# A change to a kernel

A Trainium2 kernel in raw Bass. Each change is traced through the code before it is run; then its result is given, and at the end why.

## The inputs

From the reference program:

~~~python
D_MODEL = 2048
BATCH = 1
SEQ = 256
DEPTH = 1
D_HGRN = D_MODEL // 2
HGRN_HEAD_DIM = 128
HGRN_HEADS = D_HGRN // HGRN_HEAD_DIM
D_CONV = D_MODEL - D_HGRN
D_MIX = D_HGRN + D_CONV
CONV_WIDTH = 3
CHUNK = 64
D_FF = -(-8 * D_MODEL // (3 * 256)) * 256
EPS = 1e-6
SPLIT_SIZES = (D_HGRN, D_HGRN, D_HGRN, D_HGRN, D_HGRN, D_CONV, D_CONV, D_CONV)
D_IN_PROJ = sum(SPLIT_SIZES)
SPLIT_OFFSETS = [int(o) for o in np.cumsum(SPLIT_SIZES)[:-1]]
N_HEADS_MLA = 8
Q_LORA_RANK = 512
KV_LORA_RANK = 512
QK_NOPE_DIM = 128
QK_ROPE_DIM = 64
QK_HEAD_DIM = QK_NOPE_DIM + QK_ROPE_DIM
V_HEAD_DIM = 128
MLA_WIDTH = N_HEADS_MLA * V_HEAD_DIM
N_HEADS_SB = 8
SB_HEAD_DIM = 128
SB_WIDTH = N_HEADS_SB * SB_HEAD_DIM
D_FF_2 = -(-8 * D_MODEL // (3 * 256)) * 256
D_IN = Q_LORA_RANK + KV_LORA_RANK + QK_ROPE_DIM + 3 * SB_WIDTH + 2 * D_MODEL
Q_BLOCK = 128
ROPE_THETA = 10000.0
_drawn_inputs = setup_inputs
def setup_inputs(seed=0):
    out = dict(first_inputs(seed))
    for name, value in second_inputs(seed + 1).items():
        if name != "x":
            out[name + "_2"] = value
    return out
def setup_inputs(seed=0):
    import zlib
    import numpy as np
    out = dict(_drawn_inputs(seed))
    spreads = {}
    factors = {'hgrn_norm_w': 6.934,
     'ffn_norm_w': 4.356,
     'final_norm_w': 2.677,
     'g_norm1_2': 7.138,
     'g_norm2_2': 4.209,
     'g_q_latent_2': 8.0,
     'g_kv_latent_2': 8.0,
     'g_q_head_2': 8.0,
     'g_k_head_2': 8.0}
    for name, (base, spread) in spreads.items():
        noise = np.random.default_rng([zlib.crc32(name.encode()), seed]).standard_normal(out[name].shape)
        drawn = base * np.exp(spread * noise) if base else spread * noise
        out[name] = __import__('jax').numpy.asarray(drawn.astype(out[name].dtype))
    for name, factor in factors.items():
        out[name] = (out[name] * factor).astype(out[name].dtype)
    return out
~~~

## The kernel

This version passes the check below. Parts that the changes do not touch are left out, as marked.

~~~python
from contextlib import ExitStack
import numpy as np
import concourse.bass as bass
from concourse import mybir
F32 = mybir.dt.float32
F32R = mybir.dt.float32r
U8 = mybir.dt.uint8
ALU = mybir.AluOpType
ACT = mybir.ActivationFunctionType
AX_X = mybir.AxisListType.X
ds = bass.ds
P = 128
S = 256
# ... lines 14 to 17 left out
CK = 2
RING = 4
ADA_RING = 2
EPS = 1e-6
DH = 1024
HEADS = DH // P
# ... lines 24 to 44 left out
    before = (r < t).astype(np.float32)
# ... lines 46 to 58 left out
def later(i):
    return not isinstance(i, int) or i > 0
# ... lines 61 to 72 left out
def build_program(nc, a, out):
    V, A, T = nc.vector, nc.scalar, nc.tensor
    with ExitStack() as ctx:
# ... lines 76 to 104 left out
        after = plain[:, P:2 * P]
# ... lines 106 to 120 left out
        with ExitStack() as use:
            sb("ring0_gap", [P, 8256 + 6144], stack=use)
            ada_ring0 = sb("ada_ring0", [P, ADA_RING, CK, NB], stack=use)
# ... lines 124 to 130 left out
            proj = sb("proj", [P, TT, 8256], stack=use)
# ... lines 132 to 214 left out
        ada_used, ada_summed, ada_col, ada_kept = sem("ada_used"), sem("ada_summed"), sem("ada_col"), sem("ada_kept")
# ... lines 216 to 242 left out
        def sp_chunk(sp, c, i, per, src, n=NB):
            if c >= RING or later(i):
                sp.wait_ge(lo_ready, i * per + c - RING + 1)
            sp.dma_start(raw[:, c % RING, :, 0:n], src).then_inc(raw_ready[c % RING], 16)
        def act_chunk(act, c, i, per, n=NB):
            k = c % RING
            act.wait_ge(raw_ready[k], i * (per // RING * 16) + 16 * (c // RING) + 16)
            if c >= RING or later(i):
# ... lines 251 to 272 left out
        def pe_acc_wait(pe, b, i, per):
            if b >= 2 or later(i):
# ... lines 275 to 280 left out
        def sp_pairs(sp, name, n, src, also=None):
# ... lines 282 to 288 left out
        def pe_pair(pe, name, i, at=None, parts=8, kt0=0, feed=None, late=None):
            for m in range(2):
                b = BL[name] + m
                pe_acc_wait(pe, b, i, 2)
                for k in range(parts):
                    if feed and m == 0 and not later(i):
                        feed(k)
                    pe_chunk(pe, CH[name] + parts * m + k, i, 2 * parts, acc[:, b % 2], kt0 + CK * k, k == 0, k == parts - 1,
                             late=late if m + k == 0 and not later(i) else None)
                    if at:
                        at(i, parts * m + k)
        def split_pairs(eng, chunk, name, n, readout, parts=8, at=None, feed=None):
            def pair(i):
                for m in range(2):
                    for k in range(parts):
                        if feed and m == 0 and not later(i):
                            feed(k)
                        chunk(eng, CH[name] + parts * m + k, i, 2 * parts)
                        if k == 1 and readout:
                            if m == 1:
                                readout(i, 0)
                            elif later(i):
# ... lines 311 to 375 left out
        def pe_operand(pe, g0, n, src, only=None):
# ... lines 377 to 399 left out
                cd.done(V.tensor_copy(op_hi[:, kt + kk], stage[:, G % 2, kk]))
                V.tensor_tensor(op_lo[:, kt + kk], stage[:, G % 2, kk], op_hi[:, kt + kk].bitcast(F32),
                                ALU.subtract).then_inc(op_ready if kk == CK - 1 else op_half, 1)
        def dve_operand(dve, cd, g0, n, kt0, only=None):
            for g in range(n) if only is None else only:
                G, kt = g0 + g, kt0 + CK * g
                dve.wait_ge(stage_ready, CK * (G + 1))
                cd.done(V.tensor_copy(op_hi[:, kt:kt + CK], stage[:, G % 2]))
                V.tensor_tensor(op_lo[:, kt:kt + CK], stage[:, G % 2], op_hi[:, kt:kt + CK].bitcast(F32),
                                ALU.subtract).then_inc(op_ready, 1)
        def pe_fed(pe, op, n, src):
            pe_operand(pe, OG[op], n, src, only=range(min(2, n)))
            def feed(k):
                if 0 < k and k + 1 < n:
                    pe_operand(pe, OG[op], n, src, only=[k + 1])
                if k < n:
                    pe.wait_ge(op_ready, OG[op] + k + 1)
            return feed
        s_table = sem("tables_loaded")
        def pe_busy(pe, n, width):
            for _ in range(n):
                T.matmul(aux[:, 0, 0:width], ident, plain[:, 0:width], start=True, stop=True)
        def pe_normed(pe, op, n):
            pe.wait_ge(s_table, 2 * 16)
            pe_busy(pe, 5, NB)
            def operand(g):
                G = OG[op] + g
                pe.wait_ge(stage_ready, CK * (G - 1))
                pe.wait_ge(norm_scaled, TT * (4 * (n - 1) + spread_of(g) + 1))
                for kk in range(CK):
                    for t in range(TT):
                        c = (CK * g + kk) * P
                        dst = tp[:, G % 2, kk * S + t * P:kk * S + (t + 1) * P]
                        ins = T.transpose(dst, xn[:, t, c:c + P], ident)
                ins.then_inc(tp_ready, 1)
            operand(0)
            operand(1)
            pe_busy(pe, 1, NB)
            def feed(k):
                if 0 < k < 7:
                    operand(k + 1)
                if k == 0:
                    pe.wait_ge(op_half, n + 1)
                elif k < 8:
                    pe.wait_ge(op_ready, OG[op] + k + 1)
            return feed
        def act_fed(act, op, n, scale, bias=None):
            return lambda k: act_operand(act, OG[op], n, scale, bias, only=[k]) if k < n else None
        def dve_fed(dve, cd, op, n):
            return lambda k: dve_operand(dve, cd, OG[op], n, 0, only=[k]) if k < n else None
# ... lines 450 to 459 stand in the diff
                sp.wait_ge(ada_used, i * 8 + 8 * n + k - ADA_RING + 1)
            sp.dma_start(ring[:, j], w_ada[k][:, :, ds(i * NB + n * NB, NB)]).then_inc(ada_ready[j], 16)
# ... lines 462 to 468 stand in the diff
                if m == 0:
                    ins = V.tensor_scalar(ada_acc[:], ring[:, j, kk], cact[:, 0:1], None, ALU.mult)
                else:
                    ins = V.scalar_tensor_tensor(out=ada_acc[:], in0=ring[:, j, kk], scalar=cact[:, m:m + 1],
                                                 in1=ada_acc[:], op0=ALU.mult, op1=ALU.add)
                if kk == 0:
                    cd.done(ins)
                else:
                    ins.then_inc(ada_used, 1)
                    dve.wait_ge(ada_used, i * 8 + 8 * n + k + 1)
            if k == 7:
                if n in ADA_PLAIN and not later(i):
                    dve.sem_inc(ada_folded)
                else:
                    dve.wait_ge(ada_kept, i + n) if n or later(i) else None
                    cd.done(V.transpose(aux[:, 1], ada_acc[:]))
                    V.tensor_reduce(ada_part[:], aux[:, 1].rearrange("p (b t) -> p b t", t=32), AX_X, ALU.add).then_inc(ada_folded, 1)
        def pe_ada(pe, n, i):
            pe.wait_ge(ada_folded, i + n + 1)
            if n or later(i):
                pe.wait_ge(ada_kept, i + n)
            if n in ADA_PLAIN and not later(i):
                for f in range(4):
                    mm = T.matmul(aux[:, 1, f:f + 1], ada_acc[:, f * P:(f + 1) * P], ones[:, 0:1], start=True, stop=True)
            else:
                mm = T.matmul(aux[:, 1, 0:16], quarters, ada_part[:], start=True, stop=True)
            mm.then_inc(ada_col, 1)
        def dve_ada_keep(dve, n, i):
            dve.wait_ge(ada_col, i + n + 1)
            c = ds(i * 4 + 4 * n, 4)
            if n in ADA_PLAIN and not later(i):
                V.tensor_tensor(ada[:, c], aux[:, 1, 0:4], bada[:, c], ALU.add).then_inc(ada_kept, 1)
            else:
                sums = aux[:, 1, 0:16].rearrange("p (c r) -> p r c", r=4)
                for r in range(4):
                    q = slice(32 * r, 32 * r + 32)
                    ins = V.tensor_tensor(ada[q, c], sums[q, r], bada[q, c], ALU.add)
                ins.then_inc(ada_kept, 1)
        def dve_ada_at(dve, cd, n, ring, before=True):
            def at(i, k):
                if k == 2 and (n and before or later(i)):
                    dve_ada_keep(dve, n - 1, i)
                if k in ADA_AT:
                    dve_ada(dve, cd, n, i, ADA_AT[k], ring)
            return at
        def pe_ada_at(pe, n, before=True):
            return lambda i, k: pe_ada(pe, n - 1, i) if k == 1 and (n and before or later(i)) else None
        def sp_ada_at(sp, n, ring):
            return lambda i, k: sp_ada(sp, n, i, ADA_AT[k], ring) if k in ADA_AT else None
        s_tr, s_cols, s_cact = sem("setup_transposed"), sem("setup_columns"), sem("setup_c")
# ... lines 519 to 540 left out
        def sp_in1(sp):
            for c in range(4, 32):
                sp_chunk(sp, CH["in1"] + c, 0, 32, in1_src(c // 8, c % 8))
                if c >= 16 and c - 16 in ADA_AT:
                    if ADA_AT[c - 16] == 0:
                        sp.wait_ge(sq_done, TT)
                    sp_ada(sp, A_IN1, 0, ADA_AT[c - 16], ada_ring0)
# ... lines 548 to 625 left out
        def dve_in1(dve, cd):
            for c in range(32):
# ... lines 628 to 645 left out
                if c >= 16 and c - 16 in ADA_AT:
                    if ADA_AT[c - 16] == 0:
                        dve.wait_ge(s_cact, 1)
                    dve_ada(dve, cd, A_IN1, 0, ADA_AT[c - 16], ada_ring0)
                if c == 27:
                    dve_rec_keys(dve, cd, 0)
                if c == 29:
                    dve_rec_gates(dve, cd, 0)
        def pe_in1(pe):
            def operand(g):
                if g == 0:
                    pe.wait_ge(s_first, 16)
                elif g % 2 == 0 or g == 1:
                    pe.wait_ge(s_piece[g // 2], 16)
                pe_operand(pe, OG["h1"], 8, x, only=[g])
            operand(0)
            operand(1)
            for _ in range(4):
                T.matmul(acc[:, 1, 0, 0:P], ident, ident, start=True, stop=True)
            for b in range(4):
                if b >= 2:
                    pe.wait_ge(acc_free[b % 2], 1)
                for k in range(8):
                    if b == 0:
                        if 0 < k < 7:
                            operand(k + 1)
                        if k:
                            pe.wait_ge(op_ready, OG["h1"] + k + 1)
                        else:
                            pe.wait_ge(op_half, 1)
                    pe_chunk(pe, CH["in1"] + 8 * b + k, 0, 32, acc[:, b % 2], CK * k, k == 0, k == 7,
                             late=OG["h1"] + 1 if b + k == 0 else None)
                    if b == 0 and k == 3:
                        pe_columns(pe)
        h_sem = {n: sem("rec_" + n) for n in ("abs", "exp", "ln", "k", "gates", "ones", "kept", "tr", "trq", "x", "e", "d", "s", "a", "o", "var", "root", "blk", "copied", "alone", "y")}
        def PR(c0, g):
            return proj[:, :, ds(g * GW + c0, GW)]
        def zz(g):
            return proj[:, :, DH:3 * DH].rearrange("p t (d n) -> p t d n", d=2)[:, :, :, ds(g * GW, GW)]
        ST = LEVELS + 1
        DVE_KEEPS = 5
        ACT_KEEPS = ST - DVE_KEEPS
        W_AS, W_AP, W_BS, W_BP = (j * 4 * P for j in range(4))
        def strided(ap, first, *dims):
            return bass.AP(ap.tensor, ap.offset + first, [list(ap.ap[0])] + [list(d) for d in dims])
        def two_halves(ap, first, apart, h):
            return strided(ap, first, (apart, 2), (2 * h, 4 * P // (2 * h)), (1, h))
        def two_edges(ap, first, apart, h):
            return strided(ap, first, (apart, 2), (2 * h, 4 * P // (2 * h)), (0, h))
        RC = 24
        def rec_chunk(g, k):
            return CH["in1b"] + RC * g + k
        def sp_rec(sp):
            for g in range(GROUPS):
# ... lines 700 to 707 stand in the diff
                    act.wait_ge(acc_free[p], 1)
                act.wait_ge(s_cols, 4)
            else:
                act.wait_ge(h_sem["gates"], g)
            if g == 2:
                act.wait_ge(h_sem["blk"], 3)
            A.activation(h_g[:], zz(g), ACT.Abs).then_inc(h_sem["abs"], 1)
            act.wait_ge(h_sem["abs"], g + 1)
            A.activation(h_g[:], h_g[:], ACT.Exp, scale=-1.0).then_inc(h_sem["exp"], 1)
            act.wait_ge(h_sem["exp"], g + 1)
            A.activation(h_g[:], h_g[:], ACT.Ln, bias=1.0).then_inc(h_sem["ln"], 1)
        def act_rec_keys(act, g):
            act.wait_ge(h_sem["k"], g * 2 + 1)
            A.activation(h_k[:], h_k[:], ACT.Exp, scale=-1.0).then_inc(h_sem["k"], 1)
        def act_rec_readout(act, n):
            c0, func = REC[n // 3][n % 3]
            act.wait_ge(chunk_used, CH["in1b"] + 8 * (n + 1))
            act_scaled(act, c0, acc[:, 1 if n % 3 == 2 else 0], func).then_inc(h_sem["blk"], 1)
        def act_rec_factors(act, g):
            if g:
                act.wait_ge(h_sem["d"], 2 * ST * g)
            else:
                act.wait_ge(tp_ready, OG["h1"] + 8)
            for d, first in ((0, W_AP), (1, W_BS)):
                act.wait_ge(h_sem["x"], 2 * g + d + 1)
                A.activation(h_w[:, first:first + 4 * P], tp[:, d], ACT.Exp).then_inc(h_sem["e"], 1)
        def act_trq(act, g, j):
            dst = (h_qT[:], h_kT[:, 0], h_kT[:, 1])[j]
            if g:
                act.wait_ge(h_sem["d"], 2 * ST * g)
            act.wait_ge(h_sem["tr"], g * 3 + j + 1)
            A.activation(dst, tp[:, j % 2], ACT.Copy).then_inc(h_sem["trq"], 1)
        def act_keep(act, g, s):
            act.wait_ge(h_sem["s"], g * ST + s + 1)
            if s == LEVELS:
                A.activation(h_c[:], aux[:, s % 2], ACT.Copy).then_inc(h_sem["kept"], 1)
                return
            act.wait_ge(h_sem["a"], (g + 1) * DVE_KEEPS)
            h = 1 << s
            for b in range(P // (2 * h)):
                for r, c in ((2 * b, 2 * b + 1), (2 * b + 1, 2 * b)):
                    rows_, cols_ = slice(r * h, (r + 1) * h), slice(c * h, (c + 1) * h)
                    dst = h_a[rows_].rearrange("p (x n) -> p x n", x=4)[:, :, cols_]
                    ins = A.activation(dst, aux[rows_, s % 2].rearrange("p (x n) -> p x n", x=4)[:, :, cols_], ACT.Copy)
            ins.then_inc(h_sem["kept"], 1)
        def act_rec_root(act, g):
            act.wait_ge(h_sem["var"], g + 1)
            A.activation(small[:, 3, 0:4], small[:, 2, 0:4], ACT.Sqrt).then_inc(h_sem["root"], 1)
        def act_rec(act):
            for g in range(GROUPS):
# ... lines 758 to 829 left out
            V.tensor_tensor(two_halves(qd, h, -h, h), two_halves(h_qT[:], h, -h, h), two_halves(h_w[:], W_AP + h, W_BS - W_AP - h, h),
                            ALU.mult).then_inc(h_sem["d"], 1)
        def dve_widen(dve, cd, s):
            h = 1 << s
            outer = two_halves(h_w[:], W_AS, W_BP - W_AS + h, h)
            cd.done(V.tensor_tensor(outer, outer, two_edges(h_w[:], W_AP + 2 * h - 1, W_BS - W_AP - 2 * h + 1, h), ALU.mult))
            inner = two_halves(h_w[:], W_AP + h, W_BS - W_AP - h, h)
            cd.done(V.tensor_tensor(inner, inner, two_edges(h_w[:], W_AP + h - 1, W_BS - W_AP + 1, h), ALU.mult))
        def pool_ones(pool):
            pool.wait_ge(tp_ready, OG["h1"] + 8)
            pool.wait_ge(sq_done, TT)
            for g in range(GROUPS):
                if g:
                    pool.wait_ge(h_sem["d"], 2 * ST * g)
                nc.gpsimd.memset(strided(h_w[:], W_AS, (W_BP - W_AS, 2), (1, 4 * P)), 1.0).then_inc(h_sem["ones"], 1)
        o_heads = h_o[:].rearrange("p (x n) -> p x n", x=4)
        def dve_copied(dve, g):
            dve.wait_ge(h_sem["o"], g + 1)
            v = PR(3 * DH, g)
            for x4 in range(4):
                t, h = x4 // 2, x4 % 2
                c = slice(x4 * P, (x4 + 1) * P)
                ins = V.scalar_tensor_tensor(out=h_o[:, c], in0=v[:, t, h * P:(h + 1) * P], scalar=diag[:, x4:x4 + 1],
                                             in1=tp[:, 0, c], op0=ALU.mult, op1=ALU.add)
            ins.then_inc(h_sem["copied"], 1)
        def dve_rec_norm(dve, cd, g):
            dve.wait_ge(h_sem["copied"], g + 1)
            ss, v, r = (small[:, j, 0:4] for j in (0, 1, 2))
            sq = h_sq[:].rearrange("p (x n) -> p x n", x=4)
            cd.done(V.tensor_tensor(sq, o_heads, o_heads, ALU.mult))
            cd.done(V.tensor_reduce(ss, sq, AX_X, ALU.add))
            cd.done(V.tensor_scalar(v, ss, 1.0 / P, EPS, ALU.mult, ALU.add))
            V.reciprocal(r, v).then_inc(h_sem["var"], 1)
        def dve_rec_y(dve, cd, g):
            v, y, tmp = (small[:, j, 0:4] for j in (1, 3, 4))
            dve.wait_ge(h_sem["root"], g + 1)
            cd.done(V.tensor_tensor(tmp, y, y, ALU.mult))
            cd.done(V.tensor_tensor(tmp, tmp, v, ALU.mult))
            cd.done(V.tensor_scalar(tmp, tmp, -0.5, 1.5, ALU.mult, ALU.add))
            cd.done(V.tensor_tensor(y, y, tmp, ALU.mult))
            cd.done(V.tensor_tensor(o_heads, o_heads, y.unsqueeze(2).to_broadcast([P, 4, P]), ALU.mult))
            dve.wait_ge(h_sem["blk"], 1 if g < 2 else 6)
            V.tensor_tensor(PR(4 * DH, g), PR(4 * DH, g), h_o[:].rearrange("p (t n) -> p t n", t=TT), ALU.mult).then_inc(h_sem["y"], 1)
        def dve_rec(dve, cd):
            cd.done(V.memset(h_a[:], 0.0))
            D_AT = {6: 0, 7: 1, 9: 2, 11: 3, 13: 4, 15: 5, 16: 6, 18: 7}
            dve.wait_ge(s_cols, 4)
            for g in range(GROUPS):
                last = g == GROUPS - 1
                for k in range(RC):
                    dve_chunk(dve, rec_chunk(g, k), 0, 4 * RC)
# ... lines 881 to 888 stand in the diff
                        dve_diagonal(dve, cd, g)
                    if k >= 8 and k % 2 == 0 and k // 2 - 4 < DVE_KEEPS:
                        dve_keep(dve, cd, g, k // 2 - 4)
                    if k in D_AT:
# ... lines 893 to 900 stand in the diff
                        if k == 19:
                            dve_rec_gates(dve, cd, g + 1)
                        if k == 23:
                            dve_copied(dve, g)
                    else:
                        if k == 7:
                            dve_conv_input(dve, 0)
                        if k == 15:
                            dve.wait_ge(h_sem["tr"], 3 * GROUPS)
                            V.memset(cv_u[:], 0.0).then_inc(cv["zero"], 1)
                        if 19 <= k < 23:
                            dve_conv(dve, cd, k - 19)
                        if k == 23:
                            dve_conv_input(dve, 1)
        def pe_rec(pe):
            pe.wait_ge(s_cols, 4)
            def transposed(g, j):
                if j == 2:
                    pe.wait_ge(h_sem["trq"], g * 3 + 1)
                for x4 in range(4):
                    t, h = x4 // 2, x4 % 2
                    src = (h_q[:, t], h_k[:, t, 0], h_k[:, t, 1])[j]
                    ins = T.transpose(tp[:, j % 2, x4 * P:(x4 + 1) * P], src[:, h * P:(h + 1) * P], ident)
                ins.then_inc(h_sem["tr"], 1)
            def gates_turned(g):
                pe.wait_ge(h_sem["gates"], g + 1)
                pe.wait_ge(h_sem["trq"], g * 3 + 3)
                for d in range(2):
                    for x4 in range(4):
                        t, h = x4 // 2, x4 % 2
                        ins = T.transpose(tp[:, d, x4 * P:(x4 + 1) * P], zz(g)[:, t, d, h * P:(h + 1) * P], ident)
                    ins.then_inc(h_sem["x"], 1)
            def scores(g, s):
                pe.wait_ge(h_sem["d"], 2 * (ST * g + s + 1))
                if 2 <= s < 2 + DVE_KEEPS:
                    pe.wait_ge(h_sem["a"], g * DVE_KEEPS + s - 1)
                elif s >= 2:
                    pe.wait_ge(h_sem["kept"], g * ACT_KEEPS + s - 1 - DVE_KEEPS)
# ... lines 939 to 945 stand in the diff
                    ins = T.matmul(aux[:, s % 2, x4 * P:(x4 + 1) * P], kd[:, x4 * P:(x4 + 1) * P],
                                   qd[:, y4 * P:(y4 + 1) * P], start=True, stop=True)
                ins.then_inc(h_sem["s"], 1)
            def output(g):
                pe.wait_ge(h_sem["a"], (g + 1) * DVE_KEEPS)
                pe.wait_ge(h_sem["kept"], (g + 1) * ACT_KEEPS)
                if g < 2:
                    pe.wait_ge(acc_free[1], 2)
                else:
                    pe.wait_ge(h_sem["blk"], 5)
                if g == GROUPS - 1:
                    pe.wait_ge(cv["y"], 3)
                v = PR(3 * DH, g)
                for x4 in range(4):
                    t, h = x4 // 2, x4 % 2
                    vh = [v[:, tt, h * P:(h + 1) * P] for tt in range(TT)]
                    o = tp[:, 0, x4 * P:(x4 + 1) * P]
                    T.matmul(o, h_a[:, x4 * P:(x4 + 1) * P], vh[t], start=True, stop=False)
                    x4o = (x4 + 2) % 4
                    ins = T.matmul(o, h_c[:, x4o * P:(x4o + 1) * P], vh[1 - t], start=False, stop=True)
                ins.then_inc(h_sem["o"], 1)
            for g in range(GROUPS):
                last = g == GROUPS - 1
                pe.wait_ge(h_sem["k"], g * 2 + 2)
                if g:
                    pe.wait_ge(h_sem["copied"], g)
                transposed(g, 0)
                transposed(g, 1)
                for k in range(RC):
                    if k == 0:
                        if g:
                            pe.wait_ge(h_sem["blk"], 3 * g - 1)
                        else:
                            pe.wait_ge(acc_free[0], 2)
                    if k == 8:
                        pe.wait_ge(h_sem["blk"], 3 * g + 1)
                    if k == 16:
                        if g:
                            pe.wait_ge(h_sem["blk"], 3 * g)
                        else:
# ... lines 986 to 995 stand in the diff
                    if 5 <= k <= 19 and k % 2:
                        scores(g, (k - 5) // 2)
                    if last:
                        if k == 16:
                            pe_conv(pe, 0)
                            pe_conv(pe, 1)
                        if k in (18, 19):
                            pe_conv(pe, k - 16)
                    if k == (23 if last else 21):
                        output(g)
        cv = {n: sem("conv_" + n) for n in ("u", "tr", "evac", "y", "zero")}
        yr = proj[:, :, 4 * DH:5 * DH]
        cb, cc, ch = (proj[:, :, j * DH:(j + 1) * DH] for j in (5, 6, 7))
        CV_HALF = HEADS // 2
        def conv_bank(m):
            return (tp if m < CV_HALF else aux)[:, m % 2]
        def pe_conv(pe, m):
            if m in (0, CV_HALF):
                pe.wait_ge(cv["u"], 1 + m // CV_HALF)
            if m == CV_HALF:
                pe.wait_ge(h_sem["kept"], GROUPS * ACT_KEEPS)
                pe.wait_ge(h_sem["blk"], 3 * GROUPS)
            elif m >= 2:
                pe.wait_ge(cv["y"], m - 1)
            for j, src in enumerate((cc, cb)):
                for t in range(TT):
                    ins = T.transpose(conv_bank(m)[:, (2 * j + t) * P:(2 * j + t + 1) * P], src[:, t, m * P:(m + 1) * P], ident)
            ins.then_inc(cv["tr"], 1)
        def act_conv(act, m):
            if m == 0:
                act.wait_ge(cv["zero"], 1)
            act.wait_ge(cv["tr"], m + 1)
            if m >= 2:
                act.wait_ge(cv["y"], m - 1)
            w = cols[:, C_CONV + 8 + m:C_CONV + 8 + m + 1]
            A.activation(cv_u[:, m % 2, 1:S + 1], conv_bank(m)[:, 0:S], ACT.Copy).then_inc(cv["evac"], 1)
            A.activation(cv_y[:, m % 2], conv_bank(m)[:, 0:S], ACT.Copy, scale=w).then_inc(cv["evac"], 1)
        def dve_conv_input(dve, half):
            dve.wait_ge(h_sem["blk"], 9 if half == 0 else 11)
            c = slice(half * NB, (half + 1) * NB)
            V.tensor_tensor(cc[:, :, c], cc[:, :, c], ch[:, :, c], ALU.mult).then_inc(cv["u"], 1)
        def dve_conv(dve, cd, m):
            u, y = cv_u[:, m % 2], cv_y[:, m % 2]
            dve.wait_ge(cv["evac"], 2 * m + 2)
            for j in (0, 2):
                w = cols[:, C_CONV + 8 * j + m:C_CONV + 8 * j + m + 1]
                cd.done(V.scalar_tensor_tensor(out=y, in0=u[:, j:S + j], scalar=w, in1=y, op0=ALU.mult, op1=ALU.add))
            cd.done(V.tensor_tensor(y, y, conv_bank(m)[:, S:2 * S], ALU.mult))
            h, l = (op2_hi[:, m], op2_lo[:, m]) if m < CV_HALF else (op_hi[:, HEADS + m], op_lo[:, HEADS + m])
            cd.done(V.tensor_copy(h, y))
            V.tensor_tensor(l, y, h.bitcast(F32), ALU.subtract).then_inc(cv["y"], 1)
        WK = (4, 5, 0, 1, 2, 3, 6, 7)
        LEFT = (((op2_hi, op2_lo), 0), ((op2_hi, op2_lo), 2)) + tuple(((op_hi, op_lo), kt) for kt in (0, 2, 4, 6, 12, 14))
        def sp_out1(sp):
            for c in range(32):
                b, k = c // 8, c % 8
                sp_chunk(sp, CH["out1"] + c, 0, 32, w_out[WK[k]][:, :, b * NB:(b + 1) * NB])
                if c in (5, 7, 10, 15):
# ... lines 1054 to 1059 stand in the diff
                if c == 3:
                    act_rec_readout(act, 3 * GROUPS - 1)
                    act_rec_root(act, GROUPS - 1)
                act_chunk(act, CH["out1"] + c, 0, 32)
                if c == 3:
                    act_operand(act, OG["rec"], 4, scale, only=[0, 1])
                    act_conv(act, 4)
                if c == 4:
                    act_conv(act, 5)
                    act_operand(act, OG["rec"], 4, scale, only=[2])
                if c == 5:
                    act_conv(act, 6)
                    act_operand(act, OG["rec"], 4, scale, only=[3])
                if c == 6:
                    act_conv(act, 7)
        def dve_out1(dve, cd):
            readout = readout_add(dve, "out1")
            for c in range(32):
                dve_chunk(dve, CH["out1"] + c, 0, 32)
                if c == 1:
                    dve_copied(dve, GROUPS - 1)
                    dve_rec_norm(dve, cd, GROUPS - 1)
                if c == 2:
                    dve_operand(dve, cd, OG["rec"], 4, 0, only=[0, 1])
                    dve_rec_y(dve, cd, GROUPS - 1)
                if c == 3:
                    dve_conv(dve, cd, 4)
                if c == 4:
                    dve_operand(dve, cd, OG["rec"], 4, 0, only=[2])
                    dve_conv(dve, cd, 5)
                if c == 5:
                    dve_operand(dve, cd, OG["rec"], 4, 0, only=[3])
                    dve_conv(dve, cd, 6)
                if c == 6:
                    dve_conv(dve, cd, 7)
# ... lines 1095 to 1100 stand in the diff
                pe.wait_ge(h_sem["y"], j + 1)
                pe_operand(pe, OG["rec"], 4, yr, only=[j])
            for c in range(32):
                b, k = c // 8, c % 8
                if k == 0:
                    if b < 2:
                        pe.wait_ge(h_sem["blk"], 3 * GROUPS - 1 + b)
                    else:
                        pe.wait_ge(acc_free[b % 2], BL["out1"] // 2 + 1)
                if b == 0:
                    if k in (0, 1):
                        pe.wait_ge(cv["y"], 2 * k + 2)
                    elif k < 6:
                        pe.wait_ge(op_ready, OG["rec"] + k - 1)
                    else:
                        pe.wait_ge(cv["y"], 2 * k - 6)
                left, kt = LEFT[k]
                pe_chunk(pe, CH["out1"] + c, 0, 32, acc[:, b % 2], kt, k == 0, k == 7, left=left)
                if c == 0:
                    pe.wait_ge(h_sem["copied"], GROUPS)
                    operand(0)
                    operand(1)
                if c == 1:
                    pe_conv(pe, 4)
                    pe_conv(pe, 5)
                if c == 2:
                    operand(2)
                if c == 3:
                    pe_conv(pe, 6)
# ... lines 1130 to 1135 stand in the diff
            def f(i, m):
                block_done(dve, name, i, m)
                dve.wait_ge(s_piece[2 * i + m], 32)
                xs = x[:, :, ds(i * (2 * NB) + m * NB, NB)]
                V.tensor_tensor(xs, xs, acc[:, (BL[name] + m) % 2], ALU.add).then_inc(acc_free[(BL[name] + m) % 2], 1)
            return f
        def free_after(name, n=4):
            b = BL[name] + n
            return [(b + 1) // 2, b // 2]
        def wait_free(eng, name, n=4):
            for p, v in enumerate(free_after(name, n)):
                eng.wait_ge(acc_free[p], v)
        ff = {1: {n: sem("ff1_" + n) for n in ("g", "a", "tr", "ev", "sp")}, 2: {n: sem("ff2_" + n) for n in ("g", "a", "tr", "ev", "sp")}}
        def sp_gu(sp, n, w):
            def src(i, m, k):
                return w[k][:, :, ds(i * NB + m * FF, NB)]
            ada_at = sp_ada_at(sp, A_GU1 if n == 1 else A_GU2, ada_ring2)
            def pair(i, with_ada):
                for m in range(2):
                    for k in range(8):
                        sp_chunk(sp, CH[f"gu{n}"] + 8 * m + k, i, 16, src(i, m, k))
                        if with_ada:
                            if n == 2 and not later(i) and m == 0 and k == 3:
                                sp.wait_ge(op_ready, OG["merged"] + 8)
                            ada_at(i, 8 * m + k)
            gu_turns(sp, n, pair)
        def gu_turns(eng, n, pair):
            if n == 1:
                turns(eng, 11, lambda i: pair(i, True))
                return
            pair(0, True)
            with eng.Fori(1, 4) as i:
                pair(i, True)
            pair(4, False)
            with eng.Fori(5, 11) as i:
                pair(i, False)
        TURN = 6
        def act_turn(act, n, i, part):
            f = ff[n]
            if part == 0:
                act.wait_ge(f["tr"], i + 1)
            for m in range(3 * part, min(3 * part + 3, 16)):
                r, q = divmod(m, 4)
                src = f_g[32 * q:32 * q + 32].rearrange("p t (c r x) -> p r c t x", c=4, r=4)[:, r]
                dst = hid[32 * r:32 * r + 32, ds(i * 4, 4), :].rearrange("p c (t q x) -> p q c t x", t=TT, q=4)[:, q]
                A.activation(dst, src, ACT.Copy).then_inc(f["ev"], 1)
        AHEAD = 3
        def act_ahead(act, name, ks):
            for k in ks:
                act_chunk(act, CH[name] + k, 0, 16)
        def dve_ahead(dve, name, ks):
            for k in ks:
                dve_chunk(dve, CH[name] + k, 0, 16)
        def act_gu(act, n, feed, roots=None):
            name, f = f"gu{n}", ff[n]
            p0 = BL[name] % 2
            def pair(i):
                for m in range(2):
                    for k in range(8):
                        if m == 0 and not later(i):
                            feed(k)
                        if n == 1 or later(i) or m or k >= AHEAD:
                            act_chunk(act, CH[name] + 8 * m + k, i, 16)
                        if roots and not later(i):
# ... lines 1200 to 1203 left out
                        if m == 1 and k == (4 if roots and not later(i) else 1):
                            block_done(act, name, i, 0)
                            if later(i):
# ... lines 1207 to 1217 left out
                        if 0 <= 8 * m + k - 3 < TURN and later(i):
                            act_turn(act, n, i - 1, 8 * m + k - 3)
            turns(act, 11, pair)
        def dve_product(dve, n, i, roots=None):
# ... lines 1222 to 1225 left out
            if later(i):
                dve.wait_ge(f["tr"], i)
# ... lines 1228 to 1236 left out
        def dve_turn(dve, n, i):
            V.transpose(f_g[:].rearrange("p t n -> p (t n)"), f_a[:].rearrange("p t n -> p (t n)")).then_inc(ff[n]["tr"], 1)
        def dve_gu(dve, cd, n, feed, roots=None, begun=None):
# ... lines 1240 to 1242 left out
            def pair(i, with_ada):
                if with_ada and not isinstance(i, int):
                    cd.enter(i, 1, 9)
                for m in range(2):
                    for k in range(8):
                        if m == 0 and not later(i):
                            feed(k)
                        if n == 1 or later(i) or m or k >= AHEAD:
                            dve_chunk(dve, CH[name] + 8 * m + k, i, 16)
                        if begun and not later(i) and m == 0 and k == 0:
                            begun()
                        if roots and not later(i) and m == 1 and k == 2:
                            norm_begin(dve, cd, roots)
                        if roots and not later(i) and m == 1 and k == 3:
# ... lines 1257 to 1259 left out
                        if m == 0 and k == 1 and later(i):
                            product(i - 1)
                        if m == 0 and k == 2 and later(i):
# ... lines 1263 to 1265 left out
                        elif n == 2 and isinstance(i, int) and 8 * m + k == 2:
                            dve_ada_keep(dve, ADA - 1, 0)
# ... lines 1268 to 1273 left out
        def pe_gu(pe, n, feed):
            name = f"gu{n}"
            def at(with_ada):
                def f(i, k):
                    if with_ada:
                        pe_ada_at(pe, A_GU1 if n == 1 else A_GU2, before=False)(i, k)
                    elif n == 2 and isinstance(i, int) and k == 1:
                        pe_ada(pe, ADA - 1, 0)
# ... lines 1282 to 1286 left out
            if n == 1:
                pe_ada(pe, A_DN1 - 1, 0)
# ... lines 1289 to 1295 left out
        def pe_row(pe, n, base):
            pe.wait_ge(ada_kept, base // 4 + 4)
# ... lines 1298 to 1307 left out
        def sp_dn(sp, n, w):
            for j in range(STEPS):
# ... lines 1310 to 1314 left out
                if n == 1 and 0 <= s < DN1_ADA:
                    sp_ada(sp, A_DN1 + s // 8, 0, s % 8, ada_ring2)
# ... lines 1317 to 1338 left out
        def dve_dn(dve, cd, n, lo_done, readout, roots=None):
            f, c0 = ff[n], CH[f"dn{n}"]
            for j in range(STEPS):
# ... lines 1342 to 1352 left out
                if n == 1 and j == 1:
                    dve_ada_keep(dve, A_DN1 - 1, 0)
                s = j - 2
                if n == 1 and s >= 0:
                    if s < DN1_ADA:
                        dve_ada(dve, cd, A_DN1 + s // 8, 0, s % 8, ada_ring2)
                    if s >= 8 and s % 8 == 1:
                        dve_ada_keep(dve, A_DN1 + s // 8 - 1, 0)
# ... lines 1361 to 1374 left out
        def dve_modulation(dve, cd, base, gain, kept):
            dve.wait_ge(ada_kept, kept)
            cd.done(V.scalar_tensor_tensor(out=mod[:], in0=ada[:, base:base + KT], scalar=1.0, in1=cols[:, gain:gain + KT], op0=ALU.add, op1=ALU.mult))
        def pe_dn(pe, n, lo_done):
            f, c0, b = ff[n], CH[f"dn{n}"], BL[f"dn{n}"]
            for j in range(STEPS):
# ... lines 1381 to 1388 left out
                if n == 1 and 0 <= s < DN1_ADA and s % 8 == 7:
                    pe_ada(pe, A_DN1 + s // 8, 0)
# ... lines 1391 to 1499 left out
        def sp_second(sp):
            for G in range(G_END):
# ... lines 1502 to 1513 left out
                if G - 8 in ADA_AT and G < G_UP:
                    if ADA_AT[G - 8] == 0:
                        sp.wait_ge(xw_ready, TT + 4)
                    sp_ada(sp, A_IN2, 0, ADA_AT[G - 8], ada_ring3)
# ... lines 1518 to 1531 left out
        sk = {n: sem("stick_" + n) for n in ("in", "tr", "q", "k", "z", "l", "n", "b", "tail", "w", "e", "a", "o", "op")}
        lt = {n: sem("latent_" + n) for n in ("sq", "var", "root", "ready", "tr", "ev", "split")}
        ml = {n: sem("mla_" + n) for n in ("sq", "sum", "var", "root", "in", "v", "tr", "rt", "qk", "kr", "z", "m", "e", "p", "ptr", "pt", "o", "op", "q", "kp")}
# ... lines 1535 to 1568 left out
        def act_latent(act, j):
            act.wait_ge(lt["tr"], j + 1)
# ... lines 1571 to 1577 left out
        def act_pe(act):
            act.wait_ge(lt["tr"], LG + 1)
# ... lines 1580 to 1583 left out
        def act_fetch(act, g):
            if g:
                act.wait_ge(ml["tr"], g)
# ... lines 1587 to 1600 left out
        def act_mla(act, g, at):
# ... lines 1602 to 1605 left out
            if at == 3:
                act.wait_ge(ml["tr"], g + 1)
# ... lines 1608 to 1620 left out
        def act_stick(act, g, at):
# ... lines 1622 to 1630 left out
            if at == 6:
                act.wait_ge(sk["tr"], g + 1)
# ... lines 1633 to 1799 left out
        def dve_second(dve, cd, out_readout):
            merged = lambda g: dve_operand(dve, cd, OG["merged"], 8, 0, only=[g])
            after = dve_second_steps(dve, "in2", xw2)
            for G in range(G_END):
# ... lines 1804 to 1823 left out
                if G - 8 in ADA_AT and G < G_UP:
                    dve_ada(dve, cd, A_IN2, 0, ADA_AT[G - 8], ada_ring3)
                if G == G_UP + 3:
                    dve_ada_keep(dve, A_IN2, 0)
# ... lines 1828 to 1897 left out
        def pe_latent(pe, j):
# ... lines 1899 to 1906 left out
            ins.then_inc(lt["tr"], 1)
        def pe_key_rope(pe):
# ... lines 1909 to 1912 left out
            ins.then_inc(lt["tr"], 1)
        def pe_mla(pe, g, at):
            if at == 0:
# ... lines 1916 to 1919 left out
                else:
                    pe.wait_ge(lt["ev"], CK * LG + 1)
                    pe.wait_ge(ada_kept, A_GU2)
# ... lines 1923 to 1926 left out
                ins.then_inc(ml["tr"], 1)
# ... lines 1928 to 1954 left out
        def pe_stick(pe, g, at):
            if at == 3:
# ... lines 1957 to 1965 left out
                ins.then_inc(sk["tr"], 1)
# ... lines 1967 to 2008 left out
        def pe_second(pe, h2):
            n = 0
            for G in range(G_END):
# ... lines 2012 to 2048 left out
                if G == G_UP:
                    pe_ada(pe, A_IN2, 0)
# ... lines 2051 to 2202 left out
~~~

## The check

Each version is built for the chip and then run in the instruction-level simulator with its race detector on. The run must end, and the outputs must be finite and agree with the reference within bounds. A version can fail by a data race, a semaphore race, a deadlock, NaN or inf, wrong values, a read of memory that it has not written, or a refusal by the build. The simulator fills memory that was never written with NaN and refuses most reads of bytes that still belong to an earlier tile.

## Change 1, to the kernel above

~~~diff
--- before.py
+++ after.py
@@ -450,10 +450,11 @@
         def col(base):
             return lambda m: cols[:, base + m:base + m + 1]
         ADA_AT = {3: 0, 5: 1, 7: 2, 9: 3, 11: 4, 12: 5, 14: 6, 15: 7}
-        ADA_PLAIN = (1, 2)
+        ADA_PLAIN = (1,)
         ada_folded = sem("ada_folded")
         A_IN1, A_REC, A_GU1, A_DN1, A_IN2, A_GU2 = 0, 1, 3, 14, 19, 20
-        ADA_REC = {5: 0, 7: 1, 9: 2, 11: 3, 13: 4, 15: 5, 20: 6, 21: 7}
+        ADA_REC = ({0: 0, 2: 1, 21: 2, 23: 3}, {1: 4, 3: 5, 21: 6, 23: 7})
+        ADA_OUT1 = {13: 0, 14: 1, 16: 2, 18: 3, 20: 4, 22: 5, 24: 6, 26: 7}
         def sp_ada(sp, n, i, k, ring):
             j = k % ADA_RING
             if 8 * n + k >= ADA_RING or later(i):
@@ -462,7 +463,7 @@
         def dve_ada(dve, cd, n, i, k, ring):
             j = k % ADA_RING
             dve.wait_ge(ada_ready[j], i * (128 // ADA_RING) + 128 // ADA_RING * n + 16 * (k // ADA_RING) + 16)
-            if k == 0 and (n or later(i)):
+            if k == 0 and (n > 1 or later(i)):
                 dve.wait_ge(ada_col, i + n)
             for kk in range(CK):
                 m = CK * k + kk
@@ -700,8 +701,8 @@
                 for k in range(RC):
                     c0 = REC[g][k // 8][0]
                     sp_chunk(sp, rec_chunk(g, k), 0, 4 * RC, w_in[k % 8][:, :, c0:c0 + NB])
-                    if g < 2 and k in ADA_REC:
-                        sp_ada(sp, A_REC + g, 0, ADA_REC[k], ada_ring0)
+                    if g < 2 and k in ADA_REC[g]:
+                        sp_ada(sp, A_REC, 0, ADA_REC[g][k], ada_ring0)
         def act_rec_gates(act, g):
             if g == 0:
                 for p in range(2):
@@ -881,8 +882,8 @@
                     if k == 0 and g:
                         dve_rec_norm(dve, cd, g - 1)
                     if k == 3:
-                        if g < 3:
-                            dve_ada_keep(dve, A_IN1 + g, 0)
+                        if g in (0, 2):
+                            dve_ada_keep(dve, A_IN1 + g // 2, 0)
                     if k == 4 and g:
                         dve_rec_y(dve, cd, g - 1)
                     if k == 5:
@@ -893,8 +894,8 @@
                         dve_decay(dve, cd, g, D_AT[k])
                         if D_AT[k] < LEVELS:
                             dve_widen(dve, cd, D_AT[k])
-                    if g < 2 and k in ADA_REC:
-                        dve_ada(dve, cd, A_REC + g, 0, ADA_REC[k], ada_ring0)
+                    if g < 2 and k in ADA_REC[g]:
+                        dve_ada(dve, cd, A_REC, 0, ADA_REC[g][k], ada_ring0)
                     if not last:
                         if k == 17:
                             dve_rec_keys(dve, cd, g + 1)
@@ -939,7 +940,7 @@
                 elif g:
                     pe.wait_ge(h_sem["kept"], g * ACT_KEEPS - 1 + s)
                 if s == 1:
-                    pe.wait_ge(ada_kept, min(g + 1, 3))
+                    pe.wait_ge(ada_kept, 1 if g < 2 else 2)
                 kd, qd = h_kd[:, s % 2], h_qd[:, s % 2]
                 for x4 in range(4):
                     y4 = x4 if s < LEVELS else (x4 + 2) % 4
@@ -986,10 +987,10 @@
                             pe.wait_ge(acc_free[1], 2)
                     pe_chunk(pe, rec_chunk(g, k), 0, 4 * RC, acc[:, k // 16], CK * (k % 8), k % 8 == 0, k % 8 == 7)
                     if k == 1:
-                        if g < 3:
+                        if g in (0, 2):
                             if g:
                                 pe.wait_ge(h_sem["kept"], g * ACT_KEEPS)
-                            pe_ada(pe, A_IN1 + g, 0)
+                            pe_ada(pe, A_IN1 + g // 2, 0)
                         transposed(g, 2)
                     if k == 3:
                         gates_turned(g)
@@ -1054,6 +1055,10 @@
                     if c == 5:
                         sp.wait_ge(h_sem["kept"], GROUPS * ACT_KEEPS)
                     x_piece(sp, (5, 7, 10, 15).index(c))
+                if c in ADA_OUT1:
+                    if ADA_OUT1[c] == 0:
+                        sp.wait_ge(cv["tr"], 2 * CV_HALF)
+                    sp_ada(sp, A_REC + 1, 0, ADA_OUT1[c], ada_ring0)
         def act_out1(act):
             scale = col(C_HN)
             for c in range(32):
@@ -1095,6 +1100,10 @@
                 if c in (9, 17, 25):
                     b = c // 8 - 1
                     readout(b // 2, b % 2)
+                if c in ADA_OUT1:
+                    dve_ada(dve, cd, A_REC + 1, 0, ADA_OUT1[c], ada_ring0)
+                if c == 31:
+                    dve_ada_keep(dve, A_REC + 1, 0)
             return lambda: readout(1, 1)
         def pe_out1(pe, ahead):
             def operand(j):
@@ -1130,6 +1139,8 @@
                     operand(3)
                 if c == 4:
                     pe_conv(pe, 7)
+                if c == 28:
+                    pe_ada(pe, A_REC + 1, 0)
                 if c == 30:
                     ahead()
         def readout_add(dve, name):
~~~

### Trace

**Step 1. Hunks in order.**
- Constants: `ADA_PLAIN` becomes `(1,)`; `ADA_REC` becomes two maps, one per group; `ADA_OUT1` is new (c = 13, 14, 16, 18, 20, 22, 24, 26).
- `dve_ada`: the `ada_col` wait at k == 0 now needs n > 1. Touches `ada_acc`.
- `sp_rec`: column block 1 is loaded over g = 0 and 1 into `ada_ring0`.
- `dve_rec` keep: g in (0, 2), blocks 0 and 1, from `aux[:, 1]`.
- `dve_rec` accumulate: block 1 only.
- `scores`: the `ada_kept` threshold is 1, 1, 2, 2.
- `pe_rec`: `pe_ada` at g = 0 and 2.
- `sp_out1`: block 2 loads, first behind `cv["tr"]` ≥ 8.
- `dve_out1`: accumulates block 2, keeps it at c == 31.
- `pe_out1`: `pe_ada` at c == 28, into `aux[:, 1]`.

**Step 2. The narrowed `ada_col` wait.** Block 1 at k = 0 overwrites `ada_acc` with no wait on PE. Does PE read `ada_acc` for block 0? Block 0 is outside `ADA_PLAIN`, so PE runs `T.matmul(aux[:, 1, 0:16], quarters, ada_part[:]...)`, which reads `ada_part`. The last reader of `ada_acc` is `cd.done(V.transpose(aux[:, 1], ada_acc[:]))` on the Vector queue, followed by the `tensor_reduce` that consumes its result. Block 1 is plain and never writes `ada_part`, so PE's late read of it is safe. Block 2 at k = 0 waits `ada_col` ≥ 2, and PE's plain matmuls of block 1 produce the 2. Both uses are covered.

**Step 3. Block 1 across two groups.** Ring counts, `sp.wait_ge(ada_used, 8 * n + k - 1)`:
- g = 0, k = 0: needs 7, given by Vector at in1 c = 30 (`ADA_AT` 14: 6).
- Piece 1 at chunk 2: needs 8, from in1 c = 31.
- Piece 2 at k = 21: needs 9, from k = 0. Piece 3 at 23: needs 10, from k = 2.
- g = 1: piece 4 at k = 1 needs 11, from g = 0 k = 21; piece 5 at k = 3 needs 12, from k = 23.
- Pieces 6 and 7 at 21 and 23 need 13 and 14, from g = 1 k = 1 and 3.

Each producer sits at least four chunks before SP's position, except piece 1, whose producer is three back. While SP waits there, chunks through rec k = 2 are already issued, so Vector can reach in1 c = 31. The order 0..7 is complete. `ada_ready[j]` thresholds are 64n + 16(k//2) + 16, with four DMAs of 16 per slot and block: block 1 uses 80..128, and block 2 uses 144..192. One load per slot is in flight, so the sharing hazard the Trainium skill describes in "DMA: Bandwidth & Descriptors" does not arise.

**Step 4. PE and keep for block 1.** Vector's g = 1, k = 23 increments `ada_folded` to 2 after waiting on `ada_used` 16, so the final multiply-add is complete. PE at g = 2, k = 1 waits `kept` ≥ 6, then folded ≥ 2 and `ada_kept` ≥ 1 (kept at g = 0, k = 3). It writes `aux[:, 1]`. Its earlier reader is ACT's keep of s = 7 in g = 1, which is the sixth `kept`. Vector at g = 2, k = 3 waits `ada_col` ≥ 2 and keeps, making `ada_kept` 2. PE's score s = 1 at k = 7 waits for that 2 before writing bank 1. There is no cycle: PE is at k = 1 when it gives what Vector needs at k = 3.

**Step 5. Group 1 without `pe_ada`.** The removed block carried `pe.wait_ge(h_sem["kept"], g * ACT_KEEPS)`. Does score s = 1 of g = 1 now overwrite bank 1 early? The branch `elif g: pe.wait_ge(h_sem["kept"], g * ACT_KEEPS - 1 + s)` gives 2 for s = 0 and 3 for s = 1. The third `kept` is ACT's read of s = 7. Vector's keeps came earlier through `a` ≥ 5 in `act_keep`. For g = 3, s = 1 gives 9, and `ada_kept` 2 already holds. The loss costs nothing.

**Step 6. What lies under `ada_ring0`.** `ring0_gap` is 8256 + 6144 elements. If `proj` begins at the same base, as the gap's form suggests, the ring is `proj[:, 1, 6144:8192]`, that is row t = 1 of `cc` and `ch`. The allocation lines between are left out. When does ACT write there? `REC` is left out too, but the waits locate its blocks: gates at g = 2 need blk 3, V at g ≥ 2 needs 5, the output gate at g ≥ 2 needs 6, and the conv inputs need 9 and 11. This places `cc` and `ch` among readouts 6 and later. Readout 6 waits for chunk 55 to be used, whose low part Vector makes after its ring read at chunk 47. Moving the end from k = 21 to 23 therefore still leaves it ordered.

**Step 7. The ring in out1.** At c = 13 SP waits `cv["tr"]` ≥ 8, with `CV_HALF` = 4. The eighth increment is PE's `pe_conv(7)`, after all transposes of `cc` and `cb`. `ch` is read only by `dve_conv_input`; its second half increments `cv["u"]` to 2, on which `pe_conv(4)` waits. That call also waits blk 12, covering the last ACT write. All readers and writers precede the DMA. PE reaches `pe_conv(7)` after chunk 4, and SP has issued chunk 13 by then, so it does not block itself.

Slot reuse: pieces 0 and 1 need 15 and 16, both present. Piece 2 at c = 16 needs 17 from Vector c = 13; piece 3 at 18 needs 18 from 14; piece 4 at 20 needs 19 from 16; piece 7 at 26 needs 22 from 22. No load waits on a later chunk.

**Step 8. Later tenants of that region.** Could ACT or SP begin gu1 work there before Vector's read at c = 26? ACT chunk 31 needs chunk 27 used, hence Vector's low part 27, issued after the `ada_used` wait of c = 26. SP chunk 31 waits for low part 27 likewise. The x pieces go to `x`, not to this ring.

**Step 9. Bank `aux[:, 1]` in out1.** Block 2 now transposes into it at c = 26. Conv 5 and 7 used that bank; PE wrote it, ACT copied it before `evac`, and Vector's `dve_conv(7)` at c = 6 waited `evac` ≥ 16 and closed its bank read with `cd.done`. No printed out1 line writes it afterwards; `ahead` is left out, but it runs at PE c = 30, after `pe_ada`. The fp32 transpose into PSUM is legal, since the skill's PSUM page requires 4-byte writes. At PE c = 28: folded ≥ 3 (the `tensor_reduce` that also reads the bank) and `ada_kept` ≥ 2. The matmul writes 16 columns with `start=True`.

**Step 10. Keep at c == 31 and gu1.** Vector makes low part 31 before waiting `ada_col` ≥ 3, so PE can pass 28. PE's b = 3 wait is met by the readout at c = 17. The keep takes the non-plain branch, matching PE's 16 columns, with q from 0 to 96 on both sides. gu1's i = 0 uses `before=False` on PE, so block 2 is neither repeated nor lost; block 3 then waits `ada_col` ≥ 3.

**Step 11. Weighing.** Counts, branches and banks agree. The riskiest new access is SP's DMA into `ada_ring0` over the conv inputs, closed by `sp.wait_ge(cv["tr"], 2 * CV_HALF)`. What stays open is the left-out layout and the body of `ahead`. The forecast is a pass.

Verdict before the run: it passes the check (chance of passing: 87 in 100).

### Result

The version passed the check. It also gave the right result on a Trainium2 chip.

## Why change 1 passed

A near version failed with a data race:

~~~text
RaceCondition: Single-core race (core 0)
WRITE(ada_ring0) without proper synchronization with prior op READ(proj) which is PE instruction #1932, but this WRITE is only synchronized with PE instructions through #1918. The current op is SDMA packets on HWDGE queue of SP (qSPDynamicHW) engines 0,1,2,3,4,5,6,7,8,9,10,11,12,13,14,15 (#163 on engine 0).
Prior Instruction I-11088 :  PE Matmult out=[dt.float32@aux_set+640:[[1024, 128], [1, 128]]] in=[dt.float32@plain_set:[[896, 128], [1, 128]], dt.float32@proj_set+15296:[[16512, 128], [1, 128]]] start_tensor_calc=True stop_tensor_calc=True is_transpose=True tile_size=(128, 128) tile_position=(0, 0) 
[cut]
~~~

From that version to this one:

~~~diff
--- before.py
+++ after.py
@@ -455,5 +455,5 @@
         A_IN1, A_REC, A_GU1, A_DN1, A_IN2, A_GU2 = 0, 1, 3, 14, 19, 20
         ADA_REC = ({0: 0, 2: 1, 21: 2, 23: 3}, {1: 4, 3: 5, 21: 6, 23: 7})
-        ADA_OUT1 = {10: 0, 12: 1, 14: 2, 16: 3, 19: 4, 21: 5, 23: 6, 25: 7}
+        ADA_OUT1 = {13: 0, 14: 1, 16: 2, 18: 3, 20: 4, 22: 5, 24: 6, 26: 7}
         def sp_ada(sp, n, i, k, ring):
             j = k % ADA_RING
@@ -1057,4 +1057,6 @@
                     x_piece(sp, (5, 7, 10, 15).index(c))
                 if c in ADA_OUT1:
+                    if ADA_OUT1[c] == 0:
+                        sp.wait_ge(cv["tr"], 2 * CV_HALF)
                     sp_ada(sp, A_REC + 1, 0, ADA_OUT1[c], ada_ring0)
         def act_out1(act):
~~~

The riskiest spot is the DMA of block 2 into `ada_ring0` during out1. The message confirms that the ring shares bytes with `proj`. The ring starts at 8256 + 6144 = 14400 and holds 2·2·512 = 2048 elements if `NB` is 512, so it covers row t = 1 of `cc` and `ch`.

The prior read at `proj_set+15296` is 8256 + 6144 + 7·128. That is `cc` at t = 1 in `pe_conv(7)`, and the output `aux_set+640` (512 + 128) agrees.

The near version issued piece 0 at c = 10 with no wait on `cv["tr"]`; the `ada_used` wait in `sp_ada` asks only for 15, which block 1 already gave. There `sp_chunk` asks for `lo_ready` to cover c - RING + 1 = 7 out1 chunks, 0 to 6. Vector runs `dve_conv(dve, cd, 7)` only after chunk 6, so nothing carried PE's last transposes to SP: PE was covered to #1918, and the read is #1932.

This version adds `sp.wait_ge(cv["tr"], 2 * CV_HALF)`, whose eighth increment sits on the last transpose of `pe_conv(7)`. Moving to c = 13 likely orders it as well: ten chunks are then required, and Vector makes chunk 7 and later after its `evac` wait for conv 7. The move without the wait is not run.

The rule, from code and message: a write to aliased bytes needs a semaphore path from their last reader when that reader is on another engine.

The trace in hindsight. Step 7 decided it, naming the wait and the reads it closes.

Step 3 is false: "at least four chunks before SP's position, except piece 1". Piece 0 at rec chunk 0 needs 7, given at in1 c = 30, two chunks back. It is still reachable, so nothing changes.

Step 7 errs in "SP has issued chunk 13 by then". Chunk 13 needs ten low parts, and Vector passes chunk 6 only after conv 7, so SP likely issues it after `pe_conv(7)`. The wait still cannot block.

Step 6 inferred the layout from left-out lines; the near message confirms the overlap. Steps 8 and 9 leaned on left-out chunk waits and `ahead`; the pass supports them in the simulator, and the chip result was also right.

To carry over. When a DMA is moved into a buffer that aliases a live tensor, find the tensor's last reader and count whether the issuing queue's existing waits reach past it; here chunk 10's ring wait stopped at chunk 6, just before conv 7.
